# A change to a kernel

A Trainium2 kernel in Tile. Each change is traced through the code before it is run; then its result is given, and at the end why.

## The inputs

From the reference program:

~~~python
D_MODEL = 2048
BATCH = 1
SEQ = 512
DEPTH = 1
DEC_BATCH = 8
DEC_SEQ = 1
PAST_LEN = 4096
PAGE_SIZE = 128
HEAD_DIM = 128
A_Q_HEADS = 8
A_KV_HEADS = 2
A_GQA = A_Q_HEADS // A_KV_HEADS
A_WINDOW = 128
B_GROUPS = ((128, 1), (512, 4), (2048, 16))
B_HEADS_PER_GROUP = 4
N_B_GROUPS = len(B_GROUPS)
B_HEADS = N_B_GROUPS * B_HEADS_PER_GROUP
BAND_BLOCK = 128
A_Q_W = A_Q_HEADS * HEAD_DIM
A_KV_W = A_KV_HEADS * HEAD_DIM
B_W = B_HEADS * HEAD_DIM
B_OUT_W = B_HEADS_PER_GROUP * HEAD_DIM
IN_SPLITS = (A_Q_W, A_KV_W, A_KV_W, B_W, B_W, B_W, D_MODEL, D_MODEL)
N_IN = sum(IN_SPLITS)
N_ALIBI_HEADS = A_Q_HEADS + B_HEADS
ATTN_SCALE = HEAD_DIM ** -0.5
PEER_HEADS = 8
PEER_NKEYS = 128
PEER_EXPERTS = PEER_NKEYS * PEER_NKEYS
PEER_DKEY = 128
PEER_TOPK = 16
PEER_CHUNK = 128
NORM_EPS = 1e-6
NEG_INF = -1e30
kernel_name = 'hybrid_swa_sink_dilated_peer_step'
_drawn_inputs = setup_inputs
def setup_inputs(seed: int = 0) -> dict:
    key = jax.random.key(seed)
    ks = jax.random.split(key, 24)
    def nrm(k, shape, scale):
        return jax.random.normal(k, shape, jnp.float32) * scale
    def gain(k, shape):
        return 1.0 + 0.02 * jax.random.normal(k, shape, jnp.float32)
    la = min(A_WINDOW, PAST_LEN)
    l1, l2, l3 = (min(w, PAST_LEN) for w, _ in B_GROUPS)
    return {
        'x_prompt': nrm(ks[0], (BATCH, SEQ, D_MODEL), 1.0),
        'x_sample': nrm(ks[1], (DEC_BATCH, DEC_SEQ, D_MODEL), 1.0),
        'cache_a_kv': nrm(ks[2], (DEPTH, DEC_BATCH, la, 2, A_KV_HEADS, HEAD_DIM), 1.0),
        'cache_b1_kv': nrm(ks[3], (DEPTH, DEC_BATCH, l1, 2, B_HEADS_PER_GROUP, HEAD_DIM), 1.0),
        'cache_b2_kv': nrm(ks[4], (DEPTH, DEC_BATCH, l2, 2, B_HEADS_PER_GROUP, HEAD_DIM), 1.0),
        'cache_b3_kv': nrm(ks[5], (DEPTH, DEC_BATCH, l3, 2, B_HEADS_PER_GROUP, HEAD_DIM), 1.0),
        'norm1_w': gain(ks[6], (DEPTH, D_MODEL)),
        'w_in': nrm(ks[7], (DEPTH, D_MODEL, N_IN), D_MODEL ** -0.5),
        'q_norm_a': gain(ks[8], (DEPTH, HEAD_DIM)),
        'k_norm_a': gain(ks[9], (DEPTH, HEAD_DIM)),
        'sink_a': nrm(ks[10], (DEPTH, A_Q_HEADS), 0.5),
        'q_norm_b': gain(ks[11], (DEPTH, HEAD_DIM)),
        'k_norm_b': gain(ks[12], (DEPTH, HEAD_DIM)),
        'w_branch_a': nrm(ks[13], (DEPTH, A_Q_W, D_MODEL), A_Q_W ** -0.5),
        'w_branch_b': nrm(ks[14], (DEPTH, B_OUT_W, D_MODEL), B_OUT_W ** -0.5),
        'w_out': nrm(ks[15], (DEPTH, D_MODEL, D_MODEL), D_MODEL ** -0.5),
        'norm2_w': gain(ks[16], (DEPTH, D_MODEL)),
        'peer_wq': nrm(ks[17], (DEPTH, D_MODEL, PEER_HEADS * PEER_DKEY), D_MODEL ** -0.5),
        'peer_subkeys': nrm(ks[18], (DEPTH, 2, PEER_NKEYS, PEER_DKEY // 2), (PEER_DKEY // 2) ** -0.5),
        'peer_u': nrm(ks[19], (DEPTH, PEER_EXPERTS, D_MODEL), D_MODEL ** -0.5),
        'peer_v': nrm(ks[20], (DEPTH, PEER_EXPERTS, D_MODEL), PEER_HEADS ** -0.5),
    }
def setup_inputs(seed=0):
    import zlib
    import numpy as np
    out = dict(_drawn_inputs(seed))
    spreads = {}
    factors = {'norm1_w': 2.776,
     'q_norm_a': 4.624,
     'k_norm_a': 3.571,
     'q_norm_b': 6.299,
     'k_norm_b': 4.288,
     'sink_a': 8.0,
     'norm2_w': 4.433}
    for name, (base, spread) in spreads.items():
        noise = np.random.default_rng([zlib.crc32(name.encode()), seed]).standard_normal(out[name].shape)
        drawn = base * np.exp(spread * noise) if base else spread * noise
        out[name] = __import__('jax').numpy.asarray(drawn.astype(out[name].dtype))
    for name, factor in factors.items():
        out[name] = (out[name] * factor).astype(out[name].dtype)
    return out
~~~

## The kernel

This version passes the check below. Parts that the changes do not touch are left out, as marked.

~~~python
from collections import deque
from contextlib import ExitStack
import numpy as np
import concourse.bass as bass
import concourse.bacc as bacc
import concourse.tile as tile
from concourse import mybir
from concourse.bass_utils import run_bass_kernel_spmd
import concourse._compat as _compat
def _warn_once_fixed(msg, *args, **kwargs):
    pass
_compat.warn_once_per_call_stack = _warn_once_fixed
# ... lines 13 to 19 left out
OP = mybir.AluOpType
# ... lines 21 to 23 left out
P = 128
SEQ, DB = 512, 8
T = SEQ + DB
TH = T // 2
D = 2048
KC = D // P
HD = 128
NA, NKV, NG, NJ = 8, 2, 3, 4
DIL = (1, 4, 16)
EPS = 1e-6
SCALE = HD ** -0.5
BIG = 1e32
SLOPES = [float(np.float32(2.0) ** np.float32(-8.0 * i / 20)) for i in range(1, 21)]
PH, NK, TOPK = 8, 128, 16
ND, NS = 360, 160
NA_, NB_, RB = 128, 32, 4
TT, NTT = 128, 5
TILES = [(ND + NB_, NA_), (ND, NB_)] + [(i * (ND // 3), ND // 3) for i in range(3)]
# ... lines 42 to 50 stand in the diff
WB = 3
MANUAL = ('PE', 'SP')
# ... lines 53 to 61 stand in the diff
    j = np.arange(256)[None]
    d1 = (q - j + 128).astype(np.float32)
    t1 = np.where((d1 >= 0) & (d1 <= 128), d1, np.float32(BIG))
    d4 = q - np.arange(128)[None]
    t2 = np.where(d4 >= 0, 4 * d4, BIG)
    t3 = np.where((d4 >= 0) & (d4 % 4 == 0), 4 * d4, BIG)
    return np.concatenate([t1, t2, t3], 1).astype(np.float32)
def _sample_bias():
    out = np.zeros((64, 512), np.float32)
    step = (128 - np.arange(128)).astype(np.float32)
    for r in range(64):
        kv, g = r // 32, r % 4
        out[r, :128] = -np.float32(SLOPES[kv * 4 + g]) * step
    for r in range(32):
        for g in range(NG):
            out[r, 128 + g * 128:256 + g * 128] = -np.float32(SLOPES[8 + g * 4 + r // 8]) * (step * DIL[g])
    return out
def _layout(a):
# ... lines 80 to 88 left out
    o["uT"] = f["peer_u"][0].reshape(NEXP, P, KC, P).transpose(0, 3, 2, 1)
    o["un"] = f["peer_u"][0]
    o["vn"] = f["peer_v"][0]
    o["v"] = f["peer_v"][0].reshape(NEXP // GRP, GRP, P, 8, 256).transpose(0, 3, 2, 1, 4)
# ... lines 93 to 98 left out
    for c, dil in zip(caches, (1,) + DIL):
# ... lines 100 to 103 left out
        for l, x, axes in ((ks, k, (3, 2, 0, 1)), (vs, v, (1, 2, 0, 3))):
            l.append(x.transpose(axes).reshape(P, -1, 16, P).transpose(1, 0, 2, 3))
# ... lines 106 to 126 left out
    "kb0": (2, NJ, P, 128),
    "kb1": (2, NJ, P, 512),
    "kb2": (2, NJ, P, 512),
    "s0": (DB, 128, 2 * NKV * HD),
    "s1": (DB, 128, 2 * NJ * HD),
    "s2": (DB, 512, 2 * NJ * HD),
    "s3": (DB, 2048, 2 * NJ * HD),
}
def _plan():
    p = [("win", 8 + i) for i in range(4)] + [("win", i) for i in range(8)]
    for j in range(NJ):
        for g in range(NG):
            p += [("win", b + g * 4 + j) for b in (12, 24, 36)]
    p += [("win", 48 + i) for i in range(32)]
    for c in range(0, KC, 2):
        p.append(("wba", c // 2))
# ... lines 143 to 151 stand in the diff
    nc = tc.nc
    V, A, PE, G_, S_ = nc.vector, nc.scalar, nc.tensor, nc.gpsimd, nc.sync
    perm = ExitStack()
    perm.enter_context(tc.manual_schedule(engines={getattr(mybir.EngineType, e) for e in MANUAL}))
    cp = perm.enter_context(tc.tile_pool(name="cp", bufs=1))
    wp = perm.enter_context(tc.tile_pool(name="wp", bufs=2))
    tp = perm.enter_context(tc.tile_pool(name="tp", bufs=3))
    dp = perm.enter_context(tc.tile_pool(name="dp", bufs=1, space=DRAM))
    mmp = perm.enter_context(tc.tile_pool(name="mmp", bufs=2, space=PSUM))
    cst = cp.tile([P, C_END], F32, name="cst")
    A.dma_start(cst, I["cst"])
    ident = cst[:, C_ID:C_ID + 128]
    iota = cst[:, C_IO:C_IO + 128]
    ones = cp.tile([P, P], F32, name="ones")
    V.memset(ones, 1.0)
    epst = cp.tile([P, 1], F32, name="epst")
    V.memset(epst, EPS)
    wqk = cp.tile([P, 4], F32, name="wqk")
    rstd = cp.tile([P, 2, TH], F32, name="rstd")
    osm = cp.tile([P, 12, DB], F32, name="osm")
    def slot(tag, dt, chunks=KC):
        return cp.tile([P, chunks, T], dt, name=tag, tag=tag)
    def joined(*tiles):
        at = [t[:, i] for t in tiles for i in range(t.shape[1])]
        return lambda k: at[k]
    def halves(dt):
        return joined(*(slot(tag, dt, n) for tag, n in (("S1a", 6), ("S1x", 2), ("S1b", 6), ("S1y", 2))))
# ... lines 179 to 184 left out
    def tmp0():
        return tp.tile([P, T], F32, name="t0", bufs=2)
    def tmp1():
        return tp.tile([P, T], F32, name="t1", bufs=2)
# ... lines 189 to 195 left out
    act_d = dp.tile([NSPILL, P, ND], F32, name="act_d")
    h_d = dp.tile([P, KC, NS], F32, name="h_d")
    hn_d = dp.tile([NB_, D], F32, name="hn_d")
    g_d = dp.tile([NGC, P, NK, GC], F32, name="g_d")
    clock = {"n": 0}
    pace = {}
    first, active, queue = deque(), deque(), deque()
    def soon(f, lag=1):
        first.append((clock["n"] + lag, f))
    def step():
        while len(active) < NACT and queue:
            active.append(queue.popleft())
        if active:
            g = active.popleft()
            try:
                next(g)
                active.append(g)
            except StopIteration:
                step()
    def tick():
        clock["n"] += 1
        if clock["n"] % COPY_EVERY == 0:
            emit_copy()
        if pace and clock["n"] >= pace["due"]:
            pace["due"] += next(pace["gen"], 1e9)
        if first and first[0][0] <= clock["n"]:
            first.popleft()[1]()
        else:
            step()
    def drain(all_=True):
        while first:
            first.popleft()[1]()
        while all_ and (active or queue):
            step()
    copies = []
    for ci in (3, 2, 1, 0):
        L = I[f"c{ci}"].shape[1]
        for b in range(DB):
            for r in range(1, L, 256):
                copies.append((ci, b, r, min(L, r + 256)))
    def emit_copy():
        if copies:
            ci, b, r0, r1 = copies.pop()
            S_.dma_start(O[f"s{ci}"][b, r0 - 1:r1 - 1, :], I[f"c{ci}"][b, r0:r1, :])
    def load(src):
        raw = wp.tile([P, 2048], F32, name="wr", bufs=2)
        S_.dma_start(raw, src)
        return raw
    plan = _plan()
    ahead = {}
    def split(key, parts=False):
        n, i = key
        src = I[n][i] if isinstance(i, int) else I[n][i[0], i[1]]
        src = src.rearrange("p a b -> p (a b)") if len(src.shape) == 3 else src.rearrange("p a b c -> p (a b c)")
        raw = wp.tile([P, 2048], F32, name="wr", bufs=2)
# ... lines 251 to 254 left out
        def half():
            i = len(out)
            r = raw[:, i * 1024:(i + 1) * 1024]
            h = wp.tile([P, 1024], F32R, name="wh", bufs=WB)
            A.activation(h, r, AF.Copy)
            l = wp.tile([P, 1024], F32R, name="wl", bufs=WB)
            V.tensor_tensor(l, r, h, op=OP.subtract)
            out.append((h, l))
        half()
        return out, half, rest
    def stream(key):
        w, half, _ = ahead.pop(key) if key in ahead else split(key)
# ... lines 267 to 272 left out
        if i + 1 < len(plan) and i:
            nw = split(plan[i + 1])
            ahead[plan[i + 1]] = nw
            late.append((cnt["m"] + HALF, nw))
# ... lines 277 to 285 left out
    def terms(outs, items, begin=True, end=True):
        n = len(items)
        for i, (wh, wl, yh, yl) in enumerate(items):
            for a, (u, y) in enumerate(((wh, yh), (wh, yl), (wl, yh))):
                for ps, lo, hi in outs:
                    PE.matmul(ps, u, y[lo >= ND][:, lo % ND:hi - lo + lo % ND] if isinstance(y, tuple) else y[:, lo:hi],
                              start=(begin and i == 0 and a == 0), stop=(end and i == n - 1 and a == 2))
                    cnt["m"] += (hi - lo) / TH
                    if late and cnt["m"] >= late[0][0]:
                        w, half, _ = late.pop()[1]
                        if len(w) < 2:
                            half()
                    while cnt["m"] >= (cnt["t"] + 1) * TICK:
# ... lines 299 to 302 left out
    def dot3(ps, w, x, ks=range(KC), w0=0):
        terms(ps if isinstance(ps, list) else cut(ps),
              [pick(w, w0 + i * P) + (x[0](k), x[1](k)) for i, k in enumerate(ks)])
    at = ExitStack()
    pa = at.enter_context(tc.tile_pool(name="pa", bufs=4, space=PSUM))
    n1 = ExitStack()
    n1s = n1.enter_context(tc.tile_pool(name="n1", bufs=1))
    xr = [n1s.tile([P, 2, T], F32, name=f"xr{i}") for i in range(8)]
    xsq = n1s.tile([P, 2, T], F32, name="xsq")
    def rms(src, ps):
        for h in range(2):
            PE.matmul(ps[h], ones, src[:, h * TH:(h + 1) * TH], start=True, stop=True)
        for h in range(2):
            A.activation(rstd[:, h], ps[h], AF.Ln, bias=epst, scale=1.0 / D)
        A.activation(rstd, rstd, AF.Exp, scale=-0.5)
    xw = (XH, XL)
    pre = {}
    for c in (8, 9):
        ps = psum_mm()
        pre[c] = cut(ps)
    fw = [split(plan[0], True)]
    def norm_part(i):
        for k in range(2):
            kk = i * 2 + k
            w1 = cst[:, C_N1 + kk:C_N1 + kk + 1]
            A.activation(XH(kk), xr[i][:, k], AF.Copy, scale=w1)
            V.scalar_tensor_tensor(XL(kk), xr[i][:, k], w1, XH(kk), op0=OP.mult, op1=OP.subtract)
        if i == 0:
            A.activation(xsq, xr[0], AF.Square)
        else:
            s = n1s.tile([P, 2, T], F32, name="sq", bufs=2)
            A.activation(s, xr[i], AF.Square)
            G_.tensor_tensor(xsq, xsq, s, op=OP.add)
    def first_part(t, k):
        terms(pre[8 + t], [pick(fw[t][0], k * P) + (XH(k), XL(k))], k == 0, k == KC - 1)
    for i in range(4):
        S_.dma_start(xr[i], I["xT"][:, i * 2:i * 2 + 2, :])
        if i == 0:
            fw.append(split(plan[1], True))
# ... lines 342 to 366 left out
    rps = [pa.tile([P, 512], F32, name="a")[:, :TH] for _ in range(2)]
    pre[10] = [(pa.tile([P, 512], F32, name="a")[:, :TH], h * TH, h * TH + TH) for h in range(2)]
    def start_attention():
        nonlocal qk, sp, tab, sbias, qs, kn, vn, onesR
        rms(xsq[:, 0], rps)
        n1.close()
        qk = at.enter_context(tc.tile_pool(name="qk", bufs=4))
        sp = at.enter_context(tc.tile_pool(name="sp", bufs=1))
# ... lines 375 to 383 left out
    def proj(c):
        z = tmp0()
        if c in pre:
            for h, (ps, _, _) in enumerate(pre.pop(c)):
# ... lines 388 to 394 left out
    def normed(c, wcol, name, bufs, then):
        z = proj(c)
        sq = tmp1()
        A.activation(sq, z, AF.Square)
        sH = sp.tile([P, T], F32R, name="sH", bufs=2)
        sL = sp.tile([P, T], F32R, name="sL", bufs=2)
        A.activation(sH, sq, AF.Copy)
        G_.tensor_tensor(sL, sq, sH, op=OP.subtract)
        def rest():
            rs = sp.tile([P, 2, TH], F32, name="rs", bufs=2)
            for h in range(2):
                m = pa.tile([P, 512], F32, name="a")
                PE.matmul(m[:, :TH], onesR, sH[:, h * TH:(h + 1) * TH], start=True, stop=False)
                PE.matmul(m[:, :TH], onesR, sL[:, h * TH:(h + 1) * TH], start=False, stop=True)
                A.activation(rs[:, h], m[:, :TH], AF.Ln, bias=epst, scale=1.0 / HD)
            A.activation(rs, rs, AF.Exp, scale=-0.5)
# ... lines 411 to 413 left out
        soon(rest, 3)
# ... lines 415 to 419 left out
    def k_head(c, wi, kcols, out, h, then):
        def got(n):
            V.tensor_copy(kcols, n[:, SEQ:])
            W = out.shape[-1]
            G_.dma_start(out[0, h], n[:, SEQ - W:SEQ])
            then(n)
        normed(c, cst[:, C_QK + wi:C_QK + wi + 1], "k", 5, got)
    def v_head(c, vcols, out, h, then, classes=False):
# ... lines 428 to 430 left out
        G_.dma_start(out[1, h], z[:, SEQ - W:SEQ])
        def rest():
            pt = pa.tile([P, 512], F32, name="a")
            for b in range(4):
                PE.transpose(pt[:, b * P:(b + 1) * P], by4(z, b) if classes else z[:, b * P:(b + 1) * P], ident)
            r = qk.tile([P, 4, HD], F32, name="vr", bufs=5)
            A.activation(r, pt.rearrange("p (b d) -> p b d", b=4), AF.Copy)
            then(r)
        soon(rest, 2)
    def by4(x, r):
        return x[:, :SEQ].rearrange("p (i r) -> p r i", r=4)[:, r]
    def scores(S, off, q, k, b, k0, nk, table, slope):
        ps = pa.tile([P, 512], F32, name="a")
        PE.matmul(ps[:, :nk], q[:, b * P:(b + 1) * P], k[:, k0:k0 + nk], start=True, stop=True)
        V.scalar_tensor_tensor(S[:, off:off + nk], table, -slope, ps[:, :nk], op0=OP.mult, op1=OP.add)
    def flip(S, i, n):
        m = min(4, n - i)
        pt = pa.tile([P, 512], F32, name="a")
        for t in range(m):
            PE.transpose(pt[:, t * P:(t + 1) * P], S[:, (i + t) * P:(i + t + 1) * P], ident)
        A.activation(S[:, i * P:(i + m) * P], pt[:, :m * P], AF.Copy)
    def pv(h, b, S, vblocks):
        op = pa.tile([P, 512], F32, name="a")
        for i, v in enumerate(vblocks):
            PE.matmul(op[:, :P], v, S[:, i * P:(i + 1) * P], start=(i == 0), stop=(i == len(vblocks) - 1))
        o = sp.tile([P, P], F32, name="oe", bufs=4)
        V.tensor_copy(o, op[:, :P])
        G_.dma_start(o_d[h, :, b * P:(b + 1) * P], o)
    def attn_a(h, b, c):
# ... lines 460 to 463 left out
        S = sp.tile([P, 256], F32, name="SA", bufs=NACT)
# ... lines 465 to 470 left out
        A.activation(S[:, :n * P], S[:, :n * P], AF.Exp, bias=st[:, 0:1], accum_out=st[:, 1:2])
        A.activation(st[:, 2:3], sink, AF.Exp, bias=st[:, 0:1])
# ... lines 473 to 476 left out
        for _ in range(2 - len(active)):
# ... lines 478 to 480 left out
        if not active:
# ... lines 482 to 484 left out
    def attn_b(j, q, k, vr):
        while cell["b"] == 2:
            yield
        cell["b"] += 1
# ... lines 489 to 495 left out
        for r in (0, 2):
            ps = pa.tile([P, 512], F32, name="a")
            pair = ps.rearrange("p (r g n) -> p r g n", r=2, g=2)
            for x in range(2):
                for g in range(2):
                    PE.matmul(pair[:, x, g], by4(q[1 + g], r + x), by4(k[1 + g], r + x), start=True, stop=True)
# ... lines 502 to 511 left out
        for x, S in enumerate((S0, S1)):
            for b in range(4):
                lo = P if (x, b) == (0, 0) else 0
                A.activation(S[:, b, lo:], S[:, b, lo:], AF.Exp, bias=st[x][:, 0, b:b + 1], accum_out=st[x][:, 1, b:b + 1])
        near, far = (lambda d: d.rearrange("c (b p) -> p c b", p=P)), (lambda d: d.rearrange("c (p r) -> p c r", r=4))
        G_.dma_start(near(st_d[j, 0]), st[0])
        G_.dma_start(far(st_d[j, 1]), st[1])
        yield
        G_.dma_start(so[0], near(st_d[j, 1]))
        G_.dma_start(so[1], far(st_d[j, 0]))
        for _ in range(max(2, 6 - 2 * len(active))):
            yield
        for x, S in enumerate((S0, S1)):
            f = sp.tile([P, 3, 4], F32, name=f"sf{x}", bufs=2)
            V.tensor_tensor(f[:, 2], st[x][:, 0], so[x][:, 0], op=OP.min)
            V.tensor_tensor(f[:, 0], f[:, 2], st[x][:, 0], op=OP.subtract)
            V.tensor_tensor(f[:, 1], f[:, 2], so[x][:, 0], op=OP.subtract)
            A.activation(f[:, 0:2], f[:, 0:2], AF.Exp)
# ... lines 530 to 538 left out
        for _ in range(2 - len(active)):
            yield
        for S in (S0, S1):
            flat = S.rearrange("p b n -> p (b n)")
            for i in (0, 4):
                lo = 1 if S is S0 and i == 0 else 0
                flip(flat, i + lo, i + 4)
                yield
        if not active:
            yield
        op = pa.tile([P, 512], F32, name="a")
        for b in range(4):
            for i in range(0 if b else 1, 2):
                PE.matmul(op[:, b * P:(b + 1) * P], vr[0][:, b - 1 + i, :], S0[:, b, i * P:(i + 1) * P],
                          start=(b == 0), stop=False)
        yield
        for r in range(4):
            for g in range(2):
                PE.matmul(by4(op, r), vr[1 + g][:, r, :], S1[:, r, g * P:(g + 1) * P], start=False, stop=(r == 3 and g == 1))
        o = sp.tile([P, SEQ], F32, name="ob", bufs=2)
        V.tensor_copy(o, op)
        G_.dma_start(o_d[8 + j], o)
        cell["b"] -= 1
        yield
    cell = {"b": 0}
# ... lines 564 to 568 left out
    soon(start_attention, 3)
    for kv in range(NKV):
        soon(lambda kv=kv: k_head(8 + kv, 1, kn[:, kv * DB:(kv + 1) * DB], O["ka"], kv, setter(ca[kv], "k")), 4 + kv)
    w2 = stream(plan[2])
    terms(pre[10], [pick(w2, k * P) + (XH(k), XL(k)) for k in range(KC)])
# ... lines 574 to 577 left out
    for h in range(NA):
        kv, g = divmod(h, 4)
        def ready(n, h=h, kv=kv):
            c = {"q": n, "k": ca[kv]["k"], "v": ca[kv]["v"]}
            for b in range(4):
                queue.append(attn_a(h, b, c))
        q_head(h, 0, qsa[:, kv, :, g], ready)
    OK = [O["kb0"], O["kb1"], O["kb2"]]
    for j in range(NJ):
        qq, kk, vv = [None] * 3, [None] * 3, [None] * 3
        for g in range(NG):
            c = g * 4 + j
            cols = slice(16 + c * DB, 16 + (c + 1) * DB)
# ... lines 591 to 594 left out
            def last(t, g=g, j=j, qq=qq, kk=kk, vv=vv):
                vv[g] = t
                if g == NG - 1:
                    queue.append(attn_b(j, qq, kk, vv))
# ... lines 599 to 601 left out
    def new_rows():
        pr = pa.tile([P, 512], F32, name="a")
        PE.transpose(pr[:112, 0:128], kn, ident)
        PE.transpose(pr[:112, 128:256], vn, ident)
        nr = sp.tile([112, 256], F32, name="nr")
        V.tensor_copy(nr, pr[:112, :256])
        for c in range(14):
# ... lines 609 to 612 left out
            for x in range(2):
                o0 = (x * H + h) * HD
                G_.dma_start(dst[:, dst.shape[1] - 1, o0:o0 + HD], nr[c * DB:(c + 1) * DB, x * P:(x + 1) * P])
    def sample():
        sT = sp.tile([P, 160], F32, name="sT")
        pq = pa.tile([P, 512], F32, name="a")
        PE.transpose(pq[:96, :P], qs[:, 64:], ident)
        qr = sp.tile([96, P], F32, name="qr")
        V.tensor_copy(qr, pq[:96, :P])
        G_.dma_start(q_d, qr)
        def fetch(src, i):
            x = qk.tile([P, T], F32, name="q", bufs=9)[:, :512]
            A.dma_start(x, I[src][i // 4][:, (i % 4) * 4:(i % 4) * 4 + 4].rearrange("p a b -> p (a b)"))
            return x
        def group_a(src, cols, dst):
            xs = [fetch(src, i) for i in range(4)]
            for _ in range(4):
                yield
            for i, x in enumerate(xs):
                ps = pa.tile([P, 512], F32, name="a")
                PE.matmul(ps[:64], cols, x, start=True, stop=True)
# ... lines 634 to 637 left out
        def group_b(src, rows, dst):
            got = deque()
            for c in range(24 + 3):
                if c < 24:
                    x = fetch(src, 4 + c)
                    r = qk.tile([P, T], F32, name="k", bufs=5)[:, :512]
                    A.dma_start(r, rows[c * 4:c * 4 + 4].rearrange("(o a) b -> o (a b)", o=1).to_broadcast([P, 512]))
                    got.append((x, r))
                if c >= 3:
                    x, r = got.popleft()
                    G_.tensor_tensor(x, x, r, op=OP.mult)
# ... lines 649 to 652 left out
            for _ in range(6):
# ... lines 654 to 664 left out
        PE.matmul(pl[:64, 128:129], prod[:, :64], ones[:, 0:1], start=True, stop=True)
        V.tensor_copy(la[:, 128:129], pl[:64, 128:129])
        pl2 = pa.tile([P, 512], F32, name="a")
        for g in range(NG):
            PE.transpose(pl2[:32, g * P:(g + 1) * P], sT[:, 64 + g * 32:96 + g * 32], ident)
            PE.matmul(pl2[:32, 384 + g:385 + g], prod[:, 64 + g * 32:96 + g * 32], ones[:, 0:1], start=True, stop=True)
# ... lines 671 to 678 left out
        A.activation(la, la, AF.Exp, bias=sa[:, 0:1], accum_out=sa[:, 1:2])
        A.activation(sa[:, 2:3], sr, AF.Exp, bias=sa[:, 0:1])
# ... lines 681 to 686 left out
        A.activation(lbf, lbf, AF.Exp, bias=sb[:, 0:1], accum_out=sb[:, 1:2])
# ... lines 688 to 690 left out
        V.tensor_scalar(da, ident[:64, :64], la[:, 128:129], None, op0=OP.mult)
        db = sp.tile([32, NG, 32], F32, name="db")
        for g in range(NG):
            V.tensor_scalar(db[:, g], ident[:32, :32], lb[:, g, 128:129], None, op0=OP.mult)
# ... lines 695 to 697 left out
        G_.dma_start(p_d.rearrange("(g r) m -> r g m", g=NG), lb[:, :, :P])
        pp = pa.tile([P, 512], F32, name="a")
        PE.transpose(pp[:, 0:64], la[:, :128], ident[:64, :64])
        PE.matmul(pp[:, 64:128], ones[:64, :], da, start=True, stop=True)
        for g in range(NG):
            PE.matmul(pp[:, 128 + g * 32:160 + g * 32], ones[:32, :], db[:, g], start=True, stop=True)
        pT = sp.tile([P, 64], F32, name="pT")
        A.activation(pT, pp[:, :64], AF.Copy)
# ... lines 706 to 716 left out
        PE.transpose(pt[:, :64], va, ident[:64, :64])
# ... lines 718 to 729 left out
    def load_o():
        for h in range(12):
            o = bt.tile([P, T], F32, name="ol", bufs=2)
            G_.dma_start(o[:, :SEQ], o_d[h])
            V.tensor_copy(o[:, SEQ:], osm[:, h, :])
            d, k = (oa, h) if h < 8 else (ob, h - 8)
            A.activation(d[0](k), o, AF.Copy)
            V.tensor_tensor(d[1](k), o, d[0](k), op=OP.subtract)
            yield
    def gate(n, c):
        z = proj(48 + n * KC + c)
        A.activation(z, z, AF.Exp, scale=-1.0)
        V.tensor_scalar(z, z, 1.0, None, op0=OP.add)
        s = tmp1()
        V.reciprocal(s, z)
        G_.dma_start(sg_d[n, c], s)
    br = ExitStack()
    for n in range(2):
        for c in range(KC):
            gate(n, c)
            if (n, c) == (0, 0):
                drain(False)
            if "sample" not in sl and not active and not queue:
                sl["sample"] = True
                queue.append(sample())
            if "sample" in sl and "OA" not in sl and not active and not queue and not first:
                at.close()
                slp = perm.enter_context(tc.tile_pool(name="sl", bufs=1))
# ... lines 758 to 760 left out
                bt = br.enter_context(tc.tile_pool(name="bt", bufs=1))
                queue.append(load_o())
    assert "OA" in sl
    drain()
    mH = parts(F32R)
    mL = halves(F32R)
    for c in range(KC):
# ... lines 768 to 772 left out
        for n, (w, o, nk, w0) in enumerate(((wa, oa, 8, (c % 2) * 1024), (wb, ob, 4, (c % 4) * 512))):
            g = bt.tile([P, T], F32, name=f"g{n}", bufs=2)
            G_.dma_start(g, sg_d[n, c])
# ... lines 776 to 778 left out
            t.append(g)
        V.tensor_tensor(t[0], t[0], t[1], op=OP.add)
        A.activation(mH(c), t[0], AF.Copy)
        V.tensor_tensor(mL(c), t[0], mH(c), op=OP.subtract)
    acc = slp.tile([P, KC, ND], F32, name="acc", tag="S2")
    accg = slp.tile([P, KC, NS], F32, name="accg", tag="S2g")
    HHt = slp.tile([P, KC, ND], F32R, name="HH", tag="S3")
    HGt = slp.tile([P, KC, NS], F32R, name="HG", tag="S3g")
    ssq = bt.tile([P, T], F32, name="ssq")
    def cut2(ps):
        return [(ps[:, 0, :ND], 0, ND), (ps[:, 1, :NS], ND, T)]
    for c in range(KC):
        w = stream(("wout", c))
        if c < 4:
            S_.dma_start(acc[:, c * 4:c * 4 + 4, :], I["xT"][:, c * 4:c * 4 + 4, :ND])
            S_.dma_start(accg[:, c * 4:c * 4 + 4, :], I["xT"][:, c * 4:c * 4 + 4, ND:])
        ps = psum_mm()
# ... lines 796 to 798 left out
        for a, h, b, n in ((acc, HHt, 0, ND), (accg, HGt, 1, NS)):
            V.tensor_tensor(a[:, c], a[:, c], ps[:, b, :n], op=OP.add)
            A.activation(h[:, c], a[:, c], AF.Copy, scale=w2)
            A.activation(s[:, b * ND:b * ND + n], a[:, c], AF.Square)
        if c:
            V.tensor_tensor(ssq, ssq, s, op=OP.add)
    HLt = cp.tile([P, KC, ND], F32R, name="HL", tag="S0")
    HLGt = cp.tile([P, KC, NS], F32R, name="HLG", tag="S0g")
    hw = (whole(HHt), whole(HLt))
    hg = (whole(HGt), whole(HLGt))
    for c in range(KC):
        w2 = cst[:, C_N2 + c:C_N2 + c + 1]
        V.scalar_tensor_tensor(HLt[:, c], acc[:, c], w2, HHt[:, c], op0=OP.mult, op1=OP.subtract)
        V.scalar_tensor_tensor(HLGt[:, c], accg[:, c], w2, HGt[:, c], op0=OP.mult, op1=OP.subtract)
    G_.dma_start(h_d, accg)
    def q_product(h):
        w = stream(("wq", h))
        ps = psum_mm()
        terms(cut2(ps),
              [pick(w, k * P) + tuple((d(k), g(k)) for d, g in zip(hw, hg)) for k in range(KC)])
        return ps
    psq = q_product(0)
    psr = psum_mm()
    rms(ssq, [psr[:, h, :TH] for h in range(2)])
    br.close()
    hp = perm.enter_context(tc.tile_pool(name="hp", bufs=1))
# ... lines 825 to 831 stand in the diff
    tk = ExitStack()
    i1T = ix.tile([P, ND], BF16, name="i1T")
    i2T = ix.tile([P, ND], BF16, name="i2T")
    gH = ix.tile([P, ND], F32R, name="gH")
    gL = ix.tile([P, ND], F32R, name="gL")
    rstd_ = rstd.rearrange("p h t -> p (h t)")
    def u_tile(i):
# ... lines 839 to 855 stand in the diff
    sk = k1.tile([P, 256], F32, name="sk")
    S_.dma_start(sk, I["sk"])
    HN = NTT * PH * 2 * TOPK
    s1b = cp.tile([TT, 3072], F32, name="s1b", tag="S1b")
    s1y = cp.tile([TT, 1024], F32, name="s1y", tag="S1y")
    hs = s1b[:, :HN].rearrange("p (t h c k) -> p t h c k", t=NTT, h=PH, c=2)
    hi = s1b[:, HN:2 * HN].bitcast(U32).rearrange("p (t h c k) -> p t h c k", t=NTT, h=PH, c=2)
    res = s1b[:, 2 * HN:2 * HN + 384].rearrange("p (c h k) -> p c h k", c=3, h=PH)
    hf = s1y[:, :256].rearrange("p (h c k) -> p h c k", h=PH, c=2)
    ab = s1y[:, 256:512].bitcast(U32).rearrange("p (c x) -> p c x", c=2)
    pos_ = s1y[:, 512:640]
    abf = s1y[:, 640:896].rearrange("p (c x) -> p c x", c=2)
    qT = joined(cp.tile([P, 6, T], F32, name="qT", tag="S1a"), cp.tile([P, 2, T], F32, name="qU", tag="S1x"))
    NC1 = 4 * TOPK
    NC_ = NC1 + 12 * 4
    def top16(vals, idx, src, n):
# ... lines 872 to 877 left out
    def halves_top(h):
        yield
        def score(t):
            t0, m = TILES[t]
            ps = sc_p.tile([P, 512], F32, name="sc")
            PE.matmul(ps[:m, :256], qT(h)[:, t0:t0 + m], sk, start=True, stop=True)
# ... lines 884 to 886 left out
        for t in range(NTT):
# ... lines 888 to 890 left out
            for c in range(2):
                m = TILES[t][1]
                top16(hs[:m, t, h, c], hi[:m, t, h, c], ps[:m, c * 128:c * 128 + 128], 128)
                yield
        cell["halves"] = cell.get("halves", 0) + 1
        if cell["halves"] == PH:
            queue.append(best_all())
    def best_all():
        s1a = cp.tile([TT, 3072], F32, name="s1a", tag="S1a")
        s1x = cp.tile([TT, 1024], F32, name="s1x", tag="S1x")
        bs = k1.tile([TT, PH, TOPK], F32, name="bs")
        bc = k1.tile([TT, PH * TOPK], U32, name="bc")
        sm = k1.tile([TT, PH], F32, name="sm")
        i16 = iota[:, :TOPK].unsqueeze(1).unsqueeze(1).to_broadcast([P, PH, TOPK, TOPK])
        eq = s1a[:, 1024:].rearrange("p (h s a) -> p h s a", h=PH, s=TOPK)
        def cand(t):
            m = TILES[t][1]
            c = (s1x if t % 2 else s1a)[:m, :PH * NC_].rearrange("p (h n) -> p h n", h=PH)
            G_.tensor_tensor(c[:, :, :NC1].rearrange("p h (a b) -> p h a b", a=4),
                             hs[:m, t, :, 0, 0:4].unsqueeze(3).to_broadcast([m, PH, 4, TOPK]),
                             hs[:m, t, :, 1, :].unsqueeze(2).to_broadcast([m, PH, 4, TOPK]), op=OP.add)
            G_.tensor_tensor(c[:, :, NC1:].rearrange("p h (a b) -> p h a b", a=12),
# ... lines 913 to 919 stand in the diff
            cur = nxt
            t0, m = TILES[t]
# ... lines 922 to 927 stand in the diff
            g = res_[:, 2]
            V.tensor_tensor(g, bs_, bs_[:, :, 0:1].to_broadcast([m, PH, TOPK]), op=OP.subtract)
            A.activation(g, g, AF.Exp)
            V.tensor_copy(hf_, hi[:m, t])
            V.tensor_scalar(ab_[:, 0], bc_, 4, None, op0=OP.logical_shift_right)
            V.tensor_scalar(ab_[:, 1], bc_, 2, None, op0=OP.logical_shift_right)
            V.tensor_copy(abf_, ab_)
            V.tensor_copy(ps_, bc_)
            yield
            V.scalar_tensor_tensor(abf_[:, 0], abf_[:, 1], -12.0, abf_[:, 0], op0=OP.add, op1=OP.max)
            V.tensor_scalar(abf_[:, 1], abf_[:, 0], 4.0, 48.0, op0=OP.mult, op1=OP.add)
            V.scalar_tensor_tensor(abf_[:, 1], abf_[:, 0], 16.0, abf_[:, 1], op0=OP.mult, op1=OP.min)
            V.tensor_tensor(abf_[:, 1], ps_, abf_[:, 1], op=OP.subtract)
            V.tensor_reduce(sm_, g, axis=AX.X, op=OP.add)
            V.reciprocal(sm_, sm_)
            V.tensor_tensor(g, g, sm_.unsqueeze(2).to_broadcast([m, PH, TOPK]), op=OP.mult)
            yield
            for c in range(2):
                x = abf_[:, c].rearrange("p (h s) -> p h s", h=PH)
                V.tensor_tensor(eq_, x.unsqueeze(3).to_broadcast([m, PH, TOPK, TOPK]), i16[:m], op=OP.is_equal)
                yield
                G_.tensor_tensor(eq_, eq_, hf_[:, :, c, :].unsqueeze(2).to_broadcast([m, PH, TOPK, TOPK]), op=OP.mult)
                yield
                yield
                V.tensor_reduce(res_[:, c], eq_, axis=AX.X, op=OP.add)
                yield
            rows = res_.rearrange("p c h s -> p c (h s)")
# ... lines 955 to 961 stand in the diff
                eb = k1.tile([NB_, P], F32, name="eb")
                V.scalar_tensor_tensor(eb, rows[:, 0], float(NK), rows[:, 1], op0=OP.mult, op1=OP.add)
                for x, src in ((0, eb), (1, rows[:, 2])):
                    for r in range(RB):
# ... lines 966 to 980 stand in the diff
        gp = rt.enter_context(tc.tile_pool(name="gp", bufs=1))
# ... lines 982 to 995 stand in the diff
            stg = st["g"]
# ... lines 997 to 1023 stand in the diff
            hd = k1.tile([P, 4, NS], F32, name="hd", bufs=2)
            V.tensor_tensor(hd, HGt.bitcast(F32)[:, c:c + 4], HLGt.bitcast(F32)[:, c:c + 4], op=OP.add)
            V.tensor_tensor(hd, hd, rstd_[:, ND:].unsqueeze(1).to_broadcast([P, 4, NS]), op=OP.mult)
            yield
            for lo, n in ((NB_, NA_), (0, NB_)):
                ps = sc_p.tile([P, 512], F32, name="sc")
                for i in range(4):
                    PE.transpose(ps[:n, i * P:(i + 1) * P], hd[:, i, lo:lo + n], ident)
                dst = hb[:n, c * P:(c + 4) * P] if lo else tmp0()[:n, :512]
                A.activation(dst, ps[:n], AF.Copy)
                if not lo:
                    G_.dma_start(hn_d[:, c * P:(c + 4) * P], dst)
            yield
    queue.append(hn_rows())
    for h in range(PH):
        if h:
            psq = q_product(h)
        V.tensor_tensor(qT(h)[:, :ND], psq[:, 0, :ND], rstd_[:, :ND], op=OP.mult)
        V.tensor_tensor(qT(h)[:, ND:], psq[:, 1, :NS], rstd_[:, ND:], op=OP.mult)
        queue.append(halves_top(h))
    W2 = GRP * ND
    NGRP = NEXP // GRP
    Cs, Gs, cbuf, acts = {}, {}, [], []
    nv = 0
    cpl = vp = g2 = None
    def start_experts():
        nonlocal cpl, vp, g2
        cpl = perm.enter_context(tc.tile_pool(name="cpl", bufs=1))
        vp = perm.enter_context(tc.tile_pool(name="vp", bufs=1, space=PSUM))
        ga = cp.tile([P, 2 * GL, ND], F32, name="ga", tag="S1a")
        g2 = ga.rearrange("p (x i) t -> p x (i t)", x=2)
        for tag, n in (("S1b", 4), ("S1x", 1), ("S1y", 1)):
            c8 = cp.tile([P, 2 * n, ND], F32R, name="c8" + tag, tag=tag)
            cbuf.extend((c8[:, 2 * i], c8[:, 2 * i + 1]) for i in range(n))
        for i in range(len(cbuf), NCB):
            t_ = cpl.tile([P, 2, ND], F32R, name=f"cb{i}")
            cbuf.append((t_[:, 0], t_[:, 1]))
    def gathered():
        homes = ((slp, "S3g"), (cp, "S0g"), (slp, "S2g"))
        cell["row"] = 0
        def buf():
            pool, tag = homes[cell["row"] % 3]
            cell["row"] += 1
            return pool.tile([P, D], F32, name=f"row{tag}", tag=tag)
        def rows(src, idx, S, use):
            fetched = deque()
            for j in range(S + 2):
                if j < S:
                    g = buf()
                    G_.indirect_dma_start(out=g, out_offset=None, in_=src,
                                          in_offset=bass.IndirectOffsetOnAxis(ap=idx[:, j:j + 1], axis=0))
# ... lines 1075 to 1081 stand in the diff
            V.tensor_copy(idx, e[:, 0])
            hn = hb
            if S < P:
                hn = hp.tile([P, D], F32, name="hb")
                for r in range(RB):
                    G_.dma_start(hn[r * NB_:(r + 1) * NB_], hn_d)
            def dot(j, g):
                V.scalar_tensor_tensor(g, g, 1.0, hn, op0=OP.mult, op1=OP.mult, accum_out=dots[:, j:j + 1])
            yield from rows(I["un"], idx, S, dot)
            A.activation(dots, dots, AF.Gelu)
            V.tensor_tensor(dots, dots, e[:, 1], op=OP.mult)
            sums = hp.tile([P, D], F32, name="hb")
            def add(j, g):
                if j == 0:
                    V.tensor_scalar(sums, g, dots[:, 0:1], None, op0=OP.mult)
                else:
                    V.scalar_tensor_tensor(sums, g, dots[:, j:j + 1], sums, op0=OP.mult, op1=OP.add)
            yield from rows(I["vn"], idx, S, add)
            hx = buf()[:, :KC * n].rearrange("p (c t) -> p c t", c=KC)
            G_.dma_start(hx, h_d[:, :, c0:c0 + n])
            yield PACE
            for q in range(2):
                ps = vp.tile([P, 2, 512], F32, name="gt")
                for c in range(KC // 2):
                    k = q * 8 + c
                    PE.transpose(ps[:, c // 4, (c % 4) * P:(c % 4) * P + P], sums[:, k * P:(k + 1) * P], ident)
# ... lines 1108 to 1112 left out
            G_.dma_start(O["y"][:, :, ND + c0:ND + c0 + n].rearrange("c p t -> p c t"), hx)
    def load_g(g):
        if g >= NEXP // GL:
            return
        gm = g2[:, g % 2].rearrange("p (c x) -> p c x", c=NGC)
        G_.dma_start(gm, g_d[:, :, g * GL:(g + 1) * GL, :].rearrange("c p i t -> p c (i t)"))
        Gs[g] = gm.rearrange("p c (i t) -> p c i t", i=GL)
    def c_tile(i, act):
        a3 = act.rearrange("p (c t) -> p c t", c=NGC)
        V.tensor_tensor(a3, a3, Gs[i // GL][:, :, i % GL, :], op=OP.mult)
        ch, cl = cbuf[i % NCB]
        A.activation(ch, act, AF.Copy)
        V.tensor_tensor(cl, act, ch, op=OP.subtract)
        Cs[i] = (ch, cl)
    def c_of(i):
        if i >= NEXP or i in Cs:
            return
        if i % GL == 0:
# ... lines 1131 to 1144 stand in the diff
            w = stream(("v", (g, dc // 2)))
            for _ in range(1):
                nv += 1
                ps = vp.tile([P, 2, 512], F32, name="vv") if nv % 3 == 0 else psum_mm()
                todo = []
                for dl in range(2):
                    items = [pick(w, t * 256 + dl * P) + Cs[g * GRP + t] for t in range(GRP)]
                    todo.append(([(ps[:, dl, :ND], 0, ND)], items))
                if dc or 0 < g < NGRP - 1:
                    for out, items in todo:
                        terms(out, items)
                else:
                    for out, items in todo:
                        terms(out, items[:-1], end=False)
                    for out, items in todo:
                        terms(out, items[-1:], begin=False)
                dst = acc[:, dc:dc + 2]
# ... lines 1162 to 1184 stand in the diff
            c_of(i)
        if g == NGRP - 1:
            for _ in pace["gen"]:
                pass
        v_group(g)
    while copies:
        emit_copy()
    perm.close()
def _assemble(r):
    y = r["y"].reshape(D, T).T
    def kvt(a):
        return np.ascontiguousarray(a.transpose(3, 0, 1, 2))[None, None]
    def smp(a, H):
        return a.reshape(1, DB, a.shape[1], 2, H, HD)
    return (np.ascontiguousarray(y[:SEQ]).reshape(1, SEQ, D),
            np.ascontiguousarray(y[SEQ:]).reshape(DB, 1, D),
# ... lines 1201 to 1204 left out
    I = {k: nc.dram_tensor("in_" + k, v.shape, mybir.dt.from_np(v.dtype), kind="ExternalInput").ap()
         for k, v in arrays.items()}
# ... lines 1207 to 1215 left out
~~~

## The check

Each version is built for the chip and then run in the instruction-level simulator with its race detector on. The run must end, and the outputs must be finite and agree with the reference within bounds. A version can fail by a data race, a semaphore race, a deadlock, NaN or inf, wrong values, a read of memory that it has not written, or a refusal by the build. The simulator fills memory that was never written with NaN and refuses most reads of bytes that still belong to an earlier tile. Tile gives a tile its slot at its first write; tiles of one tag take their slots in the order in which the code first writes them, while other ready work may be reordered; a deadlock over slots is found when the kernel is built. The race detector takes semaphore waits and drains, with what follows from them, as order. Queue order serves between TensorE's matmuls and transposes, except in the row-tile case below; on another engine it does not order a compute instruction's write after an earlier compute instruction's read, whatever the distance. It also counts as data races, when nothing orders them, two engines on one PSUM bank and 32-partition quadrant, reads included; two matmuls from different row tiles of one tiling mode into one bank and quadrant; and two Pool instructions in which different Q7 cores both read or both write the same 16 partitions, the cores being counted from each operand's start partition. A wait on an engine's compute instruction covers its earlier compute instructions. Most reads of SBUF or PSUM bytes last written under another tensor's name are refused, padding included.

## Change 1, to the kernel above

~~~diff
--- before.py
+++ after.py
@@ -42,9 +42,11 @@
 GC, NGC = 24, 15
 KA = 11
 NEXP = 128
-NSPILL = 72
 GRP = 8
 GL = 4
+INLINE = {g * GRP + i for g in range(NEXP // GRP) for i in ((0, 4) if g < 6 else (0, 3, 6))}
+SPILLED = [i for i in range(NEXP) if i not in INLINE]
+NSPILL = len(SPILLED)
 TICK = 16
 NACT = 3
 COPY_EVERY = 9
@@ -53,9 +55,10 @@
 HALF = 44
 NCB = 10
 NGB = 3
-PACE = 2.75
-PRE = 2
-LEAD = 3
+PACE = 2.7
+SLOW = 4.0
+LEAD = 2
+LAG = 2
 C_ID, C_IO, C_N1, C_N2, C_QK, C_SK, C_SR, C_MK, C_END = 0, 128, 256, 272, 288, 292, 300, 301, 317
 def _tables():
     q = np.arange(128)[:, None]
@@ -143,9 +146,9 @@
         if c % 4 == 0:
             p.append(("wbb", c // 4))
     p += [("wout", i) for i in range(KC)] + [("wq", i) for i in range(PH)]
-    p += [("uT", i) for i in range(NSPILL)]
+    p += [("uT", i) for i in SPILLED]
     for g in range(NEXP // GRP):
-        p += [("uT", i) for i in range(g * GRP + (g > 0), min(NEXP, g * GRP + GRP + 1)) if i >= NSPILL]
+        p += [("uT", i) for i in range(g * GRP + (g > 0), min(NEXP, g * GRP + GRP + 1)) if i in INLINE]
         p += [("v", (g, q)) for q in range(8)]
     return p
 def _program(tc, I, O):
@@ -825,7 +828,6 @@
     hb = hp.tile([P, D], F32, name="hb")
     eg = hp.tile([P, 2, P], F32, name="eg")
     egb = hp.tile([P, 2, P // RB], F32, name="egb")
-    perm.enter_context(tc.manual_schedule(engines={mybir.EngineType.PE, mybir.EngineType.SP, mybir.EngineType.Pool}))
     pr = ExitStack()
     rt = ExitStack()
     ix = rt.enter_context(tc.tile_pool(name="ix", bufs=1))
@@ -839,17 +841,16 @@
         w = stream(("uT", i))
         ps = psum_mm()[:, 0, :ND]
         dot3([(ps, 0, ND)], w, hw)
-        pre = tp.tile([P, ND], F32, name="t0", bufs=2)
-        V.tensor_tensor(pre, ps, rstd_[:, :ND], op=OP.mult)
         act = tp.tile([P, ND], F32, name="t1", bufs=2)
-        A.activation(act, pre, AF.Gelu)
+        V.tensor_tensor(act, ps, rstd_[:, :ND], op=OP.mult)
+        A.activation(act, act, AF.Gelu)
         return act
     nu = 0
     cell = {}
     def spill_u():
         nonlocal nu
-        act = u_tile(nu)
-        G_.dma_start(act_d[nu], act)
+        n, act = nu, u_tile(SPILLED[nu])
+        soon(lambda: G_.dma_start(act_d[n], act), 3)
         nu += 1
     sc_p = tk.enter_context(tc.tile_pool(name="scp", bufs=4, space=PSUM))
     k1 = tk.enter_context(tc.tile_pool(name="k1", bufs=1))
@@ -913,7 +914,18 @@
                              hs[:m, t, :, 0, 4:].unsqueeze(3).to_broadcast([m, PH, 12, 4]),
                              hs[:m, t, :, 1, 0:4].unsqueeze(2).to_broadcast([m, PH, 12, 4]), op=OP.add)
             return c
+        def by_slot(t, rows):
+            t0, m = TILES[t]
+            ps = sc_p.tile([P, 512], F32, name="sc")
+            for x in range(3):
+                PE.transpose(ps[:, x * P:x * P + m], rows[:, x], ident[:m, :m])
+            ts = slice(t0, t0 + m)
+            V.tensor_copy(i1T[:, ts], ps[:, 0:m])
+            V.tensor_copy(i2T[:, ts], ps[:, P:P + m])
+            A.activation(gH[:, ts], ps[:, 2 * P:2 * P + m], AF.Copy)
+            V.tensor_tensor(gL[:, ts], ps[:, 2 * P:2 * P + m], gH[:, ts], op=OP.subtract)
         nxt = cand(0)
+        left = None
         yield
         yield
         for t in range(NTT):
@@ -922,6 +934,9 @@
             for h in range(PH):
                 top16(bs[:m, h], bc[:m, h * TOPK:(h + 1) * TOPK], cur[:, h], NC_)
                 yield
+                if h == 4 and left:
+                    by_slot(*left)
+                    left = None
             if t + 1 < NTT:
                 nxt = cand(t + 1)
             bs_, bc_, sm_, hf_, ab_, abf_, ps_, res_, eq_ = (x[:m] for x in (bs, bc, sm, hf, ab, abf, pos_, res, eq))
@@ -955,7 +970,6 @@
             if t == 0:
                 V.scalar_tensor_tensor(eg[:, 0], rows[:, 0], float(NK), rows[:, 1], op0=OP.mult, op1=OP.add)
                 V.tensor_copy(eg[:, 1], rows[:, 2])
-                pace.update(gen=gathered(), due=clock["n"] + 1)
                 yield
                 continue
             if t == 1:
@@ -966,15 +980,12 @@
                         G_.dma_start(egb[r * NB_:(r + 1) * NB_, x], src[:, r * (P // RB):(r + 1) * (P // RB)])
                 yield
                 continue
-            ps = sc_p.tile([P, 512], F32, name="sc")
-            for x in range(3):
-                PE.transpose(ps[:, x * P:x * P + m], rows[:, x], ident[:m, :m])
-            ts = slice(t0, t0 + m)
-            V.tensor_copy(i1T[:, ts], ps[:, 0:m])
-            V.tensor_copy(i2T[:, ts], ps[:, P:P + m])
-            A.activation(gH[:, ts], ps[:, 2 * P:2 * P + m], AF.Copy)
-            V.tensor_tensor(gL[:, ts], ps[:, 2 * P:2 * P + m], gH[:, ts], op=OP.subtract)
-            yield
+            left = (t, rows)
+            yield
+        for _ in range(3):
+            yield
+        by_slot(*left)
+        yield
         queue.append(build_g())
     def build_g():
         tk.close()
@@ -982,14 +993,19 @@
         gps = rt.enter_context(tc.tile_pool(name="gps", bufs=2, space=PSUM))
         io4 = iota.unsqueeze(1).to_broadcast([P, 4, P])
         st = {}
-        eAs = cp.tile([P, 2, 4, P], BF16, name="eA", tag="S1x")
+        perm.enter_context(tc.manual_schedule(engines={mybir.EngineType.PE, mybir.EngineType.SP, mybir.EngineType.Pool}))
+        pace.update(gen=gathered(), due=clock["n"] + 1)
+        eAs = cp.tile([P, 3, 4, P], BF16, name="eA", tag="S1x")
         Bts = cp.tile([P, 2, 4, P], F32R, name="Bt", tag="S1y")
+        Btx = tp.tile([P, 4, P], F32R, name="t0", bufs=2)
+        AH = [gp.tile([P, 4, P], F32R, name=f"AH{x}") for x in range(3)]
+        AL = [gp.tile([P, 4, P], F32R, name=f"AL{x}") for x in range(2)] + [tp.tile([P, 4, P], F32R, name="t0", bufs=2)]
         todo = deque()
         def products(t0, Bt, AA):
             ps = gps.tile([P, 4, P], F32, name="gq")
             for t in range(4):
                 for x in range(2):
-                    PE.matmul(ps[:, t], Bt[:, t], AA[:, t, x], start=x == 0, stop=x == 1)
+                    PE.matmul(ps[:, t], Bt[:, t], AA[x][:, t], start=x == 0, stop=x == 1)
             ch, tl = divmod(t0, GC)
             if tl == 0:
                 st["g"] = cp.tile([P, NK, GC], F32, name="stg", tag="S1a" if ch % 2 else "S1b")
@@ -997,27 +1013,31 @@
             dst = stg[:, :, tl:tl + 4].rearrange("p i t -> p t i")
             A.activation(dst, ps, AF.Copy)
             if tl + 4 == GC:
-                G_.dma_start(g_d[ch], stg)
+                soon(lambda: G_.dma_start(g_d[ch], stg), 3)
         for n in range(ND // 4):
             t0 = n * 4
             def bc4(a, i=0, m=4):
                 return a[:, t0 + i:t0 + i + m].unsqueeze(2).to_broadcast([P, m, P])
-            eA = eAs[:, n % 2]
+            eA = eAs[:, n % 3]
             V.tensor_tensor(eA, io4, bc4(i1T), op=OP.is_equal)
-            Bt = Bts[:, n % 2]
+            Bt = Bts[:, n % 3] if n % 3 < 2 else Btx
             V.tensor_tensor(Bt, io4, bc4(i2T), op=OP.is_equal)
-            AA = gp.tile([P, 4, 2, P], F32R, name="AA", bufs=2)
-            G_.tensor_tensor(AA[:, 3, 0], eA[:, 3], bc4(gH.bitcast(F32), 3, 1)[:, 0], op=OP.mult)
+            AA = AH[n % 3], AL[n % 3]
+            G_.tensor_tensor(AA[0][:, 3], eA[:, 3], bc4(gH.bitcast(F32), 3, 1)[:, 0], op=OP.mult)
             for t in range(3):
-                A.activation(AA[:, t, 0], eA[:, t], AF.Copy, scale=gH.bitcast(F32)[:, t0 + t:t0 + t + 1])
-            G_.tensor_tensor(AA[:, :, 1], eA, bc4(gL.bitcast(F32)), op=OP.mult)
+                A.activation(AA[0][:, t], eA[:, t], AF.Copy, scale=gH.bitcast(F32)[:, t0 + t:t0 + t + 1])
+            G_.tensor_tensor(AA[1], eA, bc4(gL.bitcast(F32)), op=OP.mult)
             todo.append((t0, Bt, AA))
-            if n:
+            yield
+            if n >= LAG:
                 products(*todo.popleft())
-            yield
-            if n % 3 == 2:
-                yield
-        products(*todo.popleft())
+            if n % 3:
+                yield
+        while todo:
+            yield
+            products(*todo.popleft())
+        for _ in range(4):
+            yield
     def hn_rows():
         yield
         for c in range(0, KC, 4):
@@ -1075,7 +1095,7 @@
                     fetched.append((j, g))
                 if len(fetched) == 3 or j >= S:
                     use(*fetched.popleft())
-                yield PACE
+                yield PACE if cell.get("built") else SLOW
         for e, S, n, c0 in ((eg, P, NA_, NB_), (egb, P // RB, NB_, 0)):
             idx = hp.tile([P, P], I32, name="idx")[:, :S]
             dots = hp.tile([P, P], F32, name="dots")[:, :S]
@@ -1131,14 +1151,18 @@
             for x in (i // GL, i // GL + 1):
                 if x not in Gs:
                     load_g(x)
-        if i < NSPILL:
-            for k in range(len(acts), min(i + LEAD, NSPILL)):
-                acts.append(tp.tile([P, ND], F32, name=f"t{k % 2}", bufs=2))
-                G_.dma_start(acts[k], act_d[k])
-            act = acts[i]
-        else:
-            act = u_tile(i)
-        c_tile(i, act)
+        if i in INLINE:
+            c_tile(i, u_tile(i))
+            return
+        n = SPILLED.index(i)
+        while len(acts) < LEAD:
+            load_act()
+        c_tile(i, acts[n])
+        if len(acts) < NSPILL:
+            load_act()
+    def load_act():
+        acts.append(tp.tile([P, ND], F32, name="t0", bufs=2))
+        G_.dma_start(acts[-1], act_d[len(acts) - 1])
     def v_group(g):
         nonlocal nv
         for dc in range(0, KC, 2):
@@ -1162,23 +1186,21 @@
                 V.tensor_tensor(dst, dst, ps[:, :, :ND], op=OP.add)
                 if g == NGRP - 1:
                     (G_ if dc < KC - 2 else S_).dma_start(O["y"][dc:dc + 2, :, :ND].rearrange("c p t -> p c t"), acc[:, dc:dc + 2])
-    routed_at = None
-    while nu < NSPILL:
-        spill_u()
-        if routed_at is not None:
-            for i in range(PRE * (nu - routed_at - 1), min(GRP, PRE * (nu - routed_at))):
-                c_of(i)
-        elif not active and not queue:
-            routed_at = nu
-            rt.close()
-            pr.close()
-            start_experts()
-            load_g(0)
-    if routed_at is None:
-        drain()
+    def begin():
         rt.close()
         pr.close()
         start_experts()
+        load_g(0)
+        load_g(1)
+        cell["built"] = True
+    while nu < NSPILL:
+        spill_u()
+        if "built" not in cell and not active and not queue:
+            begin()
+    if "built" not in cell:
+        drain()
+        begin()
+    drain(False)
     c_of(0)
     for g in range(NGRP):
         for i in range(g * GRP + 1, g * GRP + GRP + 1):
~~~

### Trace

**Step 1. The hunks, in order.**
- Constants: `NSPILL` becomes `len(SPILLED)`. `INLINE` has 6·2 + 10·3 = 42 entries, so `NSPILL` is 86, up from 72, and `act_d` grows. `SLOW` and `LAG` 2 appear, and `LEAD` becomes 2.
- `_plan`: uT keys come from `SPILLED`, then `INLINE` per group.
- Pool's `manual_schedule` moves into `build_g`.
- `u_tile`: the product goes straight into `act` (tag t1), with Gelu in place. `spill_u`: its DMA goes through `soon(..., 3)`.
- `best_all`: transposes move to `by_slot`, one tile late. `gathered` is started later.
- `build_g`: three buffers each of eA, Bt, AH, AL (two in tag t0), products two behind, stg DMA through `soon(..., 3)`, four closing yields.
- `gathered`: pace 4.0 until `built`.
- `c_of`/`load_act`: spilled tiles are read back through tag t0.
- Tail: `begin()`, a fallback `drain()`, then `drain(False)`.

**Step 2. Plan against calls.** Group 0 lists range(0, 9): inline 0, 4, 8. The code calls `c_of(0)`, then 1..8, then `v_group(0)`. Group 1 lists range(9, 17): 12, 16. Group 15 lists 121..127: 123, 126. The orders agree.

**Step 3. `by_slot` and `res`.** Is `rows` overwritten before it is transposed? `rows` views `res`. Tile t+1 first writes it at `V.tensor_tensor(g, bs_, ...)`, after all eight heads, while `by_slot(*left)` is emitted at h == 4. The last tile gets three yields and then `by_slot(*left)`. Tiles 0 and 1 leave `left` None. All slotted tiles have m = 120 and write columns 0..359. This is in order.

**Step 4. Ring buffers.** At n=0, 1, 2 the buffers are 0, 1, 2, and at n=2 `products` of n=0 is emitted. n=3 reuses index 0 after that. A middle trip, n=45, uses index 0, last read by products(42), emitted at n=44. After n=89 two entries remain and `while todo` empties them. eAs needs 3·4·128·2 = 3072 bytes in S1x, and Bts 4096 bytes in S1y; the 2·520·4 = 4160-byte slots hold them. Btx and AL[2] take 2048 bytes each in t0's 2080-byte slots. The matmul operands are still F32R tiles in SBUF, so their kinds are unchanged.

**Step 5. `load_act`.** At i=1, n=0: acts 0 and 1 are loaded, `c_tile` reads acts[0], then act 2 is loaded into its slot. At n=85, `len(acts)` is already 86 and nothing is loaded. Two slots suffice, and indices match `act_d[n]`.

**Step 6. Does the routing finish within the spills?** Both deferred DMAs depend on `tick`, which runs either a due entry of `first` or one `step()`. One spill counts 16·3·360/260 = 66.5 units, or 4.15 ticks at `TICK = 16`. So 86 spills give about 357 ticks. `q_product(1..7)` gives 96 units each, 6 ticks, 42 in all. The total is about 399. The body of the `while cnt["m"]` loop is partly left out; one tick per 16 units is what its printed condition implies.

The steps needed are:
- `hn_rows`: 1 + 4·2 = 9.
- `halves_top`: at least 1 + 10 = 11 each, so 88.
- `best_all`: 2 + 5·(8+1+1+8+1) + 3 + 1 = 101.
- `build_g`: 90 + 60 + 2 + 4 = 156.

That is at least 354 steps. Each spill's `soon` takes a tick from `step()`, 86 in all, and the stg DMAs take 15. The demand is about 455 ticks against 399.

As a check on the count, the old code has 72·4.15 + 42 = 341 ticks and needs 97 + 97 + 120 = 314. By this count it finished with about six spills left; its `PRE` loop uses four. The counting method agrees with that design.

**Step 7. The state when `while nu < NSPILL` ends.** Of roughly 399 ticks, 86 go to spill DMAs and 198 to the steps before `build_g`, leaving about 115. Some ten of those are stg DMAs, so about 105 are steps of `build_g`. Five steps cover three n, so n is near 63 of 90. `cell["built"]` is unset and the fallback `drain()` runs.

**Step 8. What `drain()` does.** It first empties `first`:
`while first: first.popleft()[1]()`
and then runs
`while all_ and (active or queue): step()`.
The second loop never looks at `first` again, and the clock stands still. `build_g` runs through its remaining thirds, and each completed chunk executes `soon(lambda: G_.dma_start(g_d[ch], stg), 3)`. The four closing yields only help when ticks run. About four or five chunks, up to ch 14, are therefore queued without their DMA being emitted. An error of a few ticks does not alter this: the shortfall is over 50.

**Step 9. What follows.** `begin()` comes next. `start_experts` makes `ga` on tag S1a, and `load_g(0)` emits on Pool a DMA that reads all 15 chunks of `g_d` into `ga`. Only `drain(False)`, after `begin()`, emits the missing stg DMAs.

Tag S1a has one slot (`cp`, bufs=1). Chunk 13 is odd and sits in it. `ga`'s first write, the `load_g(0)` DMA, must wait for chunk 13's tile to be released, which depends on all its accessors, the late DMA included. That late DMA stands behind `load_g(0)` on Pool. Could Pool reorder? `manual_schedule` for Pool was entered at the start of `build_g`, and its name and placement make that queue keep code order. The two therefore wait on each other. In the same way, the ACT copy opening chunk 13 needs chunk 11's slot, and chunk 12 needs chunk 10's, where those DMAs are also late.

Were that cycle somehow broken, `load_g(0)` would still read `g_d` rows written only later in the code, which is unwritten DRAM.

**Step 10. Remaining places.** `gathered` touches `vp` only after two passes of 130 yields, more than 1000 ticks at `SLOW`; `drain()` advances no pace, so `vp` exists by then. The spill DMAs are all emitted before `c_of(0)`, at the latest by `drain(False)`. Gelu in place on `act` is one elementwise instruction after its producer and holds no further hazard.

**Step 11. Weighing.** The slot cycle between `load_g(0)` and the deferred stg DMA is met first, since slots are assigned when the kernel is built. The early read of `g_d` ranks behind it, as it needs a run. The remaining uncertainty is the tick count's left-out lines and how the builder treats the late accessor. The forecast is a deadlock over slots.

Verdict before the run: it deadlocks (chance of passing: 14 in 100).

### Result

The version deadlocked.

~~~text
DeadlockException: Deadlock detected!
Tile idx_34706 (needed by I-34708, InstTensorCopy from kernel.py::1102) is waiting for a slot of tag 'idx' (without tag= or offset=, a tile's tag is its name) of pool 'hp' (bufs=1); all of that tag's slots are held by idx_20236.
Tile wr_24289 (needed by I-24290, InstDMACopy from kernel.py::254) is waiting for a slot of tag 'wr' (without tag= or offset=, a tile's tag is its name) of pool 'wp' (bufs=2); all of that tag's slots are held by wr_24113, wr_24203.
Tile wh_24152 (needed by I-24153, InstActivation from kernel.py::262) is waiting for a slot of tag 'wh' (without tag= or offset=, a tile's tag is its name) of pool 'wp' (bufs=3); all of that tag's slots are held by wh_23442, wh_23506, wh_24115.
Tile stg_23706 (needed by I-23707, InstActivation from kernel.py::1014) is waiting for a slot of tag 'S1a' of pool 'cp' (bufs=1); all of that tag's slots are held by stg_23382.
Tile gq_23732 (needed by I-23733, InstMatmult from kernel.py::1008) is waiting for a slot of tag 'gq' (without tag= or offset=, a tile's tag is its name) of pool 'gps' (bufs=2); all of that tag's slots are held by gq_23697, gq_23715.
If the tiles on a line above must be live at the same time, raise bufs= for their tag or give some of them another tag.
  line 1235, in kernel: nc = _build(arrays)
  line 1230, in _build: with tile.TileContext(nc, schedule_with_timeline_sim=True) as tc:
~~~

## Trying a fix

Steps 8 and 9 found this: `stg_23706`, first written at kernel.py::1014, needs the one `S1a` slot that `stg_23382` holds for its late DMA. The `idx`, `wr`, `wh` and `gq` lines follow. A repair can emit stored entries inside `drain()`, before later trips and `load_g(0)`.

~~~diff
--- before.py
+++ after.py
@@ -231,4 +231,6 @@
         while all_ and (active or queue):
             step()
+            while first:
+                first.popleft()[1]()
     copies = []
     for ci in (3, 2, 1, 0):
~~~

Each chunk finished in the fallback `drain()` now gets its DMA on Pool right after the step that completed it, so chunks two apart can share a slot and `load_g(0)` finds all of `g_d` written. Ticks keep their lag of 3. The earlier `drain()` runs `load_o`, which defers nothing. Risks are the space of the `AH` and `AL` buffers beside `hp` and `ix`, and a second slot cycle in the `t0` read-back; both look smaller than the cured fault. Chance of passing: 80 in 100.

The patched version passed the check.

The patched version passed in the simulator and was not run on a chip. The run confirms that emitting stored entries after each step of `drain()` cures the fault; neither the space of `AH` and `AL` nor the `t0` read-back failed. It does not show how many chunks were late. In the fallback alone, the patch gives up the lag of 3 for the `stg` DMAs. No further printed place needs mending.

## Why change 1 failed

The deciding rule is code order combined with one-slot tags. Once the spills have ended, the held `stg` DMAs also stand behind the rest of `build_g`'s multiplies on Pool, whose order `manual_schedule` fixes. Those multiplies write `AH` and `AL` again only after products that the blocked ACT copy holds up. The earlier kernel issued `G_.dma_start(g_d[ch], stg)` at once, so its `drain()` left nothing behind.

On a chip. The build stops while the instructions are being ordered, so no program exists and nothing reaches a chip.

The trace in hindsight. The forecast was right, and by the real cause. Steps 8 and 9 decided it. Step 11 is false in one point: the cycle through `load_g(0)` is not the one met first. Pool already stops at `build_g`'s own multiplies, which stand before `load_g(0)`, and step 9 does not name that link. Its remark that chunk 13 sits in the `S1a` slot is false too: the message shows a `stg` tile still waiting for that slot, so chunk 13, the last odd chunk, never got it. Recounted: 86 spills, at least 9 + 88 + 101 + 156 = 354 steps, at least 455 ticks needed against about 399.

Steps 6 and 7 rest on the left-out body of the tick loop and on left-out lines that may hold yields. The result settles that doubt in favour of the fallback. "About four or five chunks" is an estimate. The id gap from `stg_23706` to `wr_24113`, 407 at 17 or 18 per n, suggests that chunk 9's DMA was already stuck, hence likely six.

The second fault of step 9, `load_g(0)` reading `g_d` before its writes are emitted, was not met by a run. The patched version does not have it, since `drain()` now emits those writes before `begin()`.

To carry over. When an immediate DMA becomes a deferred callback, check every drain path: a callback enqueued while draining must be emitted, on its manually ordered queue, before any work there that waits, directly or through other engines, for a later tile that needs the slot it holds. It must also be emitted before any code that reads what it writes.
